# Splitting the row-broadcast of the RMS-norm factors into two queued tasks, for both norms

A Trainium2 kernel in Tile, reviewed for correctness before it was run.

## The reference

~~~python
import jax, jax.numpy as jnp
from jax import lax
import numpy as np
D_MODEL = 2048
BATCH = 1
SEQ = 256
DEPTH = 1
FOX_HEADS = 8
FOX_HD = 128
FOX_WIDTH = FOX_HEADS * FOX_HD
Q_BLOCK = 128
MLSTM_HEADS = 4
MLSTM_DQK = 128
MLSTM_DV = 256
MLSTM_QK_WIDTH = MLSTM_HEADS * MLSTM_DQK
MLSTM_V_WIDTH = MLSTM_HEADS * MLSTM_DV
MLSTM_CHUNK = 64
D_FF = 5632
CONV_W = 3
EPS = 1e-6
OFF_FQ = 0
OFF_FK = OFF_FQ + FOX_WIDTH
OFF_FV = OFF_FK + FOX_WIDTH
OFF_FF = OFF_FV + FOX_WIDTH
OFF_MQ = OFF_FF + FOX_HEADS
OFF_MK = OFF_MQ + MLSTM_QK_WIDTH
OFF_MV = OFF_MK + MLSTM_QK_WIDTH
OFF_MO = OFF_MV + MLSTM_V_WIDTH
OFF_MI = OFF_MO + MLSTM_V_WIDTH
OFF_MF = OFF_MI + MLSTM_HEADS
OFF_GA = OFF_MF + MLSTM_HEADS
OFF_GM = OFF_GA + D_MODEL
D_IN = OFF_GM + D_MODEL
kernel_name = "hybrid_fox_mlstm_convffn"
def rmsnorm(x, g):
    x32 = x.astype(jnp.float32)
    y = x32 * lax.rsqrt(jnp.mean(x32 * x32, axis=-1, keepdims=True) + EPS)
    return (y * g.astype(jnp.float32)).astype(x.dtype)
def forgetting_attention(q, k, v, log_f):
    B, S, H, D = q.shape
    F = jnp.cumsum(log_f, axis=1).transpose(0, 2, 1)
    scale = D ** -0.5
    outs = []
    for blk in range(S // Q_BLOCK):
        q0, q1 = blk * Q_BLOCK, (blk + 1) * Q_BLOCK
        qb = q[:, q0:q1].astype(jnp.float32)
        kb = k[:, :q1].astype(jnp.float32)
        vb = v[:, :q1]
        logits = jnp.einsum('bqhd,bkhd->bhqk', qb, kb) * scale
        logits = logits + F[:, :, q0:q1, None] - F[:, :, None, :q1]
        q_pos = q0 + jnp.arange(Q_BLOCK)
        k_pos = jnp.arange(q1)
        causal = k_pos[None, :] <= q_pos[:, None]
        logits = jnp.where(causal, logits, -jnp.inf)
        p = jax.nn.softmax(logits, axis=-1)
        outs.append(jnp.einsum('bhqk,bkhd->bqhd', p.astype(vb.dtype), vb))
    return jnp.concatenate(outs, axis=1)
def mlstm_chunkwise(q, k, v, i_pre, log_f):
    B, S, H, DK = q.shape
    DV = v.shape[-1]
    L = MLSTM_CHUNK
    NC = S // L
    f32 = jnp.float32
    def chunks(a):
        return a.astype(f32).reshape(B, NC, L, H, a.shape[-1]).transpose(1, 0, 3, 2, 4)
    def gchunks(a):
        return a.astype(f32).reshape(B, NC, L, H).transpose(1, 0, 3, 2)
    qc = chunks(q) * (DK ** -0.5)
    kc, vc = chunks(k), chunks(v)
    ic, fc = gchunks(i_pre), gchunks(log_f)
    causal = jnp.tril(jnp.ones((L, L), dtype=bool))
    def step(carry, inp):
        C, n, m = carry
        qt, kt, vt, it, ft = inp
        b = jnp.cumsum(ft, axis=-1)
        dlog = b[..., :, None] - b[..., None, :] + it[..., None, :]
        dlog = jnp.where(causal, dlog, -jnp.inf)
        inter = b + m[..., None]
        m_row = jnp.maximum(inter, dlog.max(axis=-1))
        s = jnp.einsum('bhtd,bhsd->bhts', qt, kt) * jnp.exp(dlog - m_row[..., None])
        inter_w = jnp.exp(inter - m_row)
        num = inter_w[..., None] * jnp.einsum('bhtd,bhde->bhte', qt, C) + jnp.einsum('bhts,bhse->bhte', s, vt)
        den = inter_w * jnp.einsum('bhtd,bhd->bht', qt, n) + s.sum(axis=-1)
        h = num / jnp.maximum(jnp.abs(den), jnp.exp(-m_row))[..., None]
        bL = b[..., -1]
        w_log = bL[..., None] - b + it
        m_new = jnp.maximum(bL + m, w_log.max(axis=-1))
        decay = jnp.exp(bL + m - m_new)
        ws = jnp.exp(w_log - m_new[..., None])
        C_new = decay[..., None, None] * C + jnp.einsum('bhs,bhsd,bhse->bhde', ws, kt, vt)
        n_new = decay[..., None] * n + jnp.einsum('bhs,bhsd->bhd', ws, kt)
        return (C_new, n_new, m_new), h
    init = (jnp.zeros((B, H, DK, DV), f32), jnp.zeros((B, H, DK), f32), jnp.zeros((B, H), f32))
    _, hs = lax.scan(step, init, (qc, kc, vc, ic, fc))
    return hs.transpose(1, 0, 3, 2, 4).reshape(B, S, H, DV).astype(v.dtype)
def causal_dwconv(u, w, b):
    S = u.shape[1]
    up = jnp.pad(u, ((0, 0), (CONV_W - 1, 0), (0, 0)))
    out = b
    for j in range(CONV_W):
        out = out + up[:, j:j + S] * w[j]
    return out
def setup_inputs(seed: int = 0) -> dict:
    key = jax.random.key(seed)
    ks = jax.random.split(key, 20)
    nrm = lambda k, shape, s: jax.random.normal(k, shape, jnp.float32) * s
    L = DEPTH
    return {
        "x": nrm(ks[0], (BATCH, SEQ, D_MODEL), 1.0),
        "norm1_g": 1.0 + nrm(ks[1], (L, D_MODEL), 0.1),
        "w_in": nrm(ks[2], (L, D_MODEL, D_IN), D_MODEL ** -0.5),
        "fox_f_bias": jnp.linspace(1.0, 4.0, FOX_HEADS, dtype=jnp.float32)[None] + nrm(ks[3], (L, FOX_HEADS), 0.1),
        "q_norm_g": 1.0 + nrm(ks[4], (L, FOX_HD), 0.1),
        "k_norm_g": 1.0 + nrm(ks[5], (L, FOX_HD), 0.1),
        "m_i_bias": nrm(ks[6], (L, MLSTM_HEADS), 0.1),
        "m_f_bias": jnp.linspace(3.0, 6.0, MLSTM_HEADS, dtype=jnp.float32)[None] + nrm(ks[7], (L, MLSTM_HEADS), 0.1),
        "m_norm_g": 1.0 + nrm(ks[8], (L, MLSTM_HEADS, MLSTM_DV), 0.1),
        "w_proj_a": nrm(ks[9], (L, FOX_WIDTH, D_MODEL), FOX_WIDTH ** -0.5),
        "w_proj_m": nrm(ks[10], (L, MLSTM_V_WIDTH, D_MODEL), MLSTM_V_WIDTH ** -0.5),
        "w_out": nrm(ks[11], (L, D_MODEL, D_MODEL), D_MODEL ** -0.5),
        "norm2_g": 1.0 + nrm(ks[12], (L, D_MODEL), 0.1),
        "w_up": nrm(ks[13], (L, D_MODEL, 2 * D_FF), D_MODEL ** -0.5),
        "conv_w": nrm(ks[14], (L, CONV_W, 2 * D_FF), CONV_W ** -0.5),
        "conv_b": nrm(ks[15], (L, 2 * D_FF), 0.02),
        "w_down": nrm(ks[16], (L, D_FF, D_MODEL), D_FF ** -0.5),
    }
def reference(x, norm1_g, w_in, fox_f_bias, q_norm_g, k_norm_g, m_i_bias, m_f_bias,
              m_norm_g, w_proj_a, w_proj_m, w_out, norm2_g, w_up, conv_w, conv_b, w_down):
    B, S, _ = x.shape
    for l in range(DEPTH):
        h = rmsnorm(x, norm1_g[l])
        z = jnp.einsum('bsd,de->bse', h, w_in[l])
        fq = rmsnorm(z[..., OFF_FQ:OFF_FK].reshape(B, S, FOX_HEADS, FOX_HD), q_norm_g[l])
        fk = rmsnorm(z[..., OFF_FK:OFF_FV].reshape(B, S, FOX_HEADS, FOX_HD), k_norm_g[l])
        fv = z[..., OFF_FV:OFF_FF].reshape(B, S, FOX_HEADS, FOX_HD)
        f_logf = jax.nn.log_sigmoid((z[..., OFF_FF:OFF_MQ] + fox_f_bias[l]).astype(jnp.float32))
        a_out = forgetting_attention(fq, fk, fv, f_logf).reshape(B, S, FOX_WIDTH)
        mq = z[..., OFF_MQ:OFF_MK].reshape(B, S, MLSTM_HEADS, MLSTM_DQK)
        mk = z[..., OFF_MK:OFF_MV].reshape(B, S, MLSTM_HEADS, MLSTM_DQK)
        mv = z[..., OFF_MV:OFF_MO].reshape(B, S, MLSTM_HEADS, MLSTM_DV)
        m_o = jax.nn.sigmoid(z[..., OFF_MO:OFF_MI]).reshape(B, S, MLSTM_HEADS, MLSTM_DV)
        m_ipre = (z[..., OFF_MI:OFF_MF] + m_i_bias[l]).astype(jnp.float32)
        m_logf = jax.nn.log_sigmoid((z[..., OFF_MF:OFF_GA] + m_f_bias[l]).astype(jnp.float32))
        hm = mlstm_chunkwise(mq, mk, mv, m_ipre, m_logf)
        m_out = (rmsnorm(hm, m_norm_g[l]) * m_o).reshape(B, S, MLSTM_V_WIDTH)
        g_a = jax.nn.sigmoid(z[..., OFF_GA:OFF_GM])
        g_m = jax.nn.sigmoid(z[..., OFF_GM:D_IN])
        merged = (g_a * jnp.einsum('bse,ed->bsd', a_out, w_proj_a[l])
                  + g_m * jnp.einsum('bse,ed->bsd', m_out, w_proj_m[l]))
        x = x + jnp.einsum('bsd,de->bse', merged, w_out[l])
        h2 = rmsnorm(x, norm2_g[l])
        u = causal_dwconv(jnp.einsum('bsd,df->bsf', h2, w_up[l]), conv_w[l], conv_b[l])
        u_gate, u_val = u[..., :D_FF], u[..., D_FF:]
        x = x + jnp.einsum('bsf,fd->bsd', jax.nn.silu(u_gate) * u_val, w_down[l])
    return x
_drawn_inputs = setup_inputs
def setup_inputs(seed=0):
    import zlib
    import numpy as np
    out = dict(_drawn_inputs(seed))
    spreads = {}
    factors = {'q_norm_g': 3.284, 'k_norm_g': 2.945, 'm_i_bias': 200.0, 'conv_b': 4.05}
    for name, (base, spread) in spreads.items():
        noise = np.random.default_rng([zlib.crc32(name.encode()), seed]).standard_normal(out[name].shape)
        drawn = base * np.exp(spread * noise) if base else spread * noise
        out[name] = __import__('jax').numpy.asarray(drawn.astype(out[name].dtype))
    for name, factor in factors.items():
        out[name] = (out[name] * factor).astype(out[name].dtype)
    return out
~~~

## The kernel before

This version passed the check below.

~~~python
from contextlib import ExitStack
import numpy as np
import concourse.bass as bass
import concourse.tile as tile
from concourse import mybir
from concourse._compat import with_exitstack
from concourse.masks import make_causal_mask, make_identity, make_upper_triangular
F32 = mybir.dt.float32
F32R = mybir.dt.float32r
BF16 = mybir.dt.bfloat16
AF = mybir.ActivationFunctionType
ALU = mybir.AluOpType
AX = mybir.AxisListType
P = 128
D = 2048
S = 256
KD = D // P
FH, FD = 8, 128
MH, MDK, MDV = 4, 128, 256
FOXW = FH * FD
MW = MH * MDV
DFF = 5632
NF = DFF // P
EPS = 1e-6
BIG = 1e30
NG = 16
MOG = (348, 346, 346)
V_PAIRS = "pSpSpSpp"
G_PAIRS = "pSpSpSpp"
WO_PAIRS = "pSpSpSpp"
Y_PAIRS = "p" + "Sp" * 10 + "p"
N_S = Y_PAIRS.count("S")
PROJ = ("w_proj_a", "w_proj_m")
P_ORDER = ((0, 0), (0, 1), (0, 2), (1, 0), (0, 3), (1, 1), (1, 2), (1, 3))
C_G1, C_G2, C_QG, C_KG, C_MG, C_CONV = 0, 16, 32, 33, 34, 42
CST = C_CONV + 2 * NF * 4
class Lazy:
    def __init__(self, f):
        self.f = f
    def __getitem__(self, i):
        return self.f(i)
@with_exitstack
def trunk(ctx: ExitStack, tc: tile.TileContext, a):
    nc = tc.nc
    const = ctx.enter_context(tc.tile_pool(name="const", bufs=1))
    wpool = ctx.enter_context(tc.tile_pool(name="wpool", bufs=3))
    big = ctx.enter_context(tc.tile_pool(name="big", bufs=1))
    work = ctx.enter_context(tc.tile_pool(name="work", bufs=2))
    dram = ctx.enter_context(tc.tile_pool(name="dram", bufs=1, space=bass.MemoryType.DRAM))
    psacc = ctx.enter_context(tc.tile_pool(name="psacc", bufs=4, space=bass.MemoryType.PSUM))
    psaux = ctx.enter_context(tc.tile_pool(name="psaux", bufs=4, space=bass.MemoryType.PSUM))
    def acc_tile(name):
        return psacc.tile([P, 512], F32, tag="acc", name=name)
    def aux_tile(name):
        return psaux.tile([P, 512], F32, tag="aux", name=name)
    def a8(name, shape, dtype=F32):
        return big.tile([P, *shape], dtype, tag="a8", bufs=14, name=name)
    def scratch(name, shape, tag="w2k", bufs=4):
        return work.tile(shape, F32, tag=tag, bufs=bufs, name=name)
    def junk_tile(n):
        return work.tile([P, 512], BF16, tag="junk", bufs=1, name="junk")[:, :n]
    def small(name, shape, bufs=4):
        return work.tile(shape, F32, tag=f"s_{name}", bufs=bufs, name=name)
    chunks, subs_of = [], []
    def add_chunk(ap, n, pieces=("whole", "whole")):
        subs_of.extend((len(chunks), i, kind) for i, kind in enumerate(pieces))
        chunks.append((ap, n, ap.tensor.name))
    def add_b(ap, n):
        for i in range(ap.shape[0]):
            add_chunk(ap[i], 4 * n)
    for i in range(8):
        add_chunk(a["w_mog0"][i], 2 * (MOG[0] + MOG[1]))
    add_b(a["w_mog1"], MOG[2])
    def add_pairs(ap, patterns):
        for i, kind in enumerate("".join(patterns)):
            pieces = ("b", "b21", "t13", "t24") if kind == "S" else ("whole", "whole")
            add_chunk(ap[i], 2048, pieces)
    add_b(a["w_fox"], 512)
    add_pairs(a["w_v"], [V_PAIRS] * 2)
    add_b(a["w_mqk"], 512)
    add_pairs(a["w_g"], [G_PAIRS] * 4)
    add_b(a["w_p"], 512)
    add_pairs(a["w_out"], [WO_PAIRS] * 2)
    n = len(subs_of)
    add_b(a["w_up"], 512)
    subs_of[n + 1], subs_of[n + 2] = subs_of[n + 2], subs_of[n + 1]
    add_pairs(a["w_dn"], [Y_PAIRS] * 2)
    raws, subs, s_tiles, last_of = {}, {}, {"of": None}, {}
    n_chunk = len(chunks)
    def load_chunk(i, part=None):
        if i >= n_chunk or (i in raws and part != 1):
            return
        src, n, _ = chunks[i]
        if i not in raws:
            raws[i] = wpool.tile([P, 2048], F32, tag="raw", bufs=3, name=f"raw{i}")
        c = slice(0, n) if part is None else slice(part * n // 2, (part + 1) * n // 2)
        nc.sync.dma_start(raws[i][:, c], src[:, c])
    def split_sub(j):
        if j >= len(subs_of) or j in subs:
            return
        i, s, kind = subs_of[j]
        load_chunk(i)
        if j < KD:
            put(hT[j][:, 0, :], hT[j][:, 1, :], xT[j], cst[:, C_G1 + j : C_G1 + j + 1])
        n = 512 if kind == "b21" else chunks[i][1] // 2
        raw, sums = raws[i], s_tiles.get("sums")
        if kind == "whole":
            src = raw[:, s * n : (s + 1) * n]
        elif kind == "b":
            src = raw[:, 512:1536]
            if s_tiles["of"] != chunks[i][2]:
                s_tiles["of"] = chunks[i][2]
                s_tiles["sums"] = a8(f"sums{i}", [2048])
            sums = s_tiles["sums"]
            with tc.issue_after(last_of["wl"].ins):
                nc.vector.tensor_tensor(
                    sums[:, :1024].rearrange("p (i c) -> p i c", i=2),
                    raw[:, :512].unsqueeze(1).to_broadcast([P, 2, 512]),
                    src.rearrange("p (i c) -> p i c", i=2), ALU.subtract,
                )
        elif kind == "b21":
            src = raw[:, 1536:]
            nc.vector.tensor_tensor(sums[:, 1024:1536], raw[:, 1024:1536], sums[:, :512], ALU.subtract)
        elif kind == "t13":
            src = sums[:, :1024]
            nc.vector.tensor_tensor(sums[:, 1536:], raw[:, 1536:], sums[:, 1024:1536], ALU.subtract)
        else:
            src = sums[:, 1024:]
        wh = wpool.tile([P, 1024], F32R, tag="wh", bufs=4, name=f"wh{j}")
        wl = wpool.tile([P, 1024], F32R, tag="wl", bufs=4, name=f"wl{j}")
        nc.scalar.activation(wh[:, :n], src, AF.Copy)
        last_of["wl"] = nc.vector.tensor_tensor(
            wl[:, :n], src, wh[:, :n].bitcast(F32), ALU.subtract
        )
        subs[j] = (wh[:, :n], wl[:, :n])
    state = {"sub": 0}
    def next_sub(ahead=2):
        j = state["sub"]
        state["sub"] = j + 1
        i = subs_of[j][0]
        for c in range(i, i + 3):
            load_chunk(c)
        for q in range(j, j + ahead):
            split_sub(q)
        return subs.pop(j)
    tasks, soon = [], []
    def run_tasks(n):
        if n and soon:
            soon.pop(0)()
        for _ in range(min(n, len(tasks))):
            tasks.pop(0)()
    def put(hi, lo, src, scale=None):
        if scale is None:
            nc.scalar.activation(hi, src, AF.Copy)
            return nc.vector.tensor_tensor(lo, src, hi.bitcast(F32), ALU.subtract)
        else:
            nc.scalar.activation(hi, src, AF.Copy, scale=scale)
            nc.vector.scalar_tensor_tensor(
                out=lo, in0=src, scalar=scale, in1=hi.bitcast(F32), op0=ALU.mult, op1=ALU.subtract
            )
    def operand(name, n=KD):
        ts = [a8(f"{name}{i}", [4, 2, S], F32R) for i in range((n + 3) // 4)]
        return [ts[k // 4][:, k % 4] for k in range(n)], [
            ts[m // 2][:, 2 * (m % 2) : 2 * (m % 2) + 2] for m in range(n // 2)
        ]
    def put_pair(pair, src):
        return put(pair[:, :, 0, :], pair[:, :, 1, :], src.rearrange("p (k s) -> p k s", k=2))
    def put_sums(src, dst, keep):
        a11, a21, a12, a22 = (src[:, i * P : (i + 1) * P] for i in range(4))
        n = 4 if keep else 3
        sv = scratch("sv", [P, n * P])
        s2, s3, s4 = (sv[:, i * P : (i + 1) * P] for i in range(3))
        s1 = sv[:, 3 * P :] if keep else a21
        nc.vector.tensor_tensor(s3, a21, a11, ALU.subtract)
        nc.vector.tensor_tensor(s1, a21, a22, ALU.add)
        nc.vector.tensor_tensor(s2, s1, a11, ALU.subtract)
        nc.vector.tensor_tensor(s4, a12, s2, ALU.subtract)
        put(dst[0], dst[1], sv)
    def mm(out, lhsT, rhs, start, stop):
        last_of["mm"] = nc.tensor.matmul(out, lhsT, rhs, start=start, stop=stop)
    def product_b(outs, act, k, wh, wl, first, last):
        for tok in range(2):
            t = slice(tok * P, (tok + 1) * P)
            for o, w in zip(outs[tok], wh):
                mm(o, act[k][:, 1, t], w, first, False)
            for o, w in zip(outs[tok], wh):
                mm(o, act[k][:, 0, t], w, False, False)
            for o, w in zip(outs[tok], wl):
                mm(o, act[k][:, 0, t], w, False, last)
    def block_b(name, act, n_k, n, k0=0, per_chunk=1, per_sub=0, pool=acc_tile):
        outs = [[pool(f"{name}_{tok}")[:, :n]] for tok in range(2)]
        for k in range(0, n_k, 2):
            wh, wl = next_sub()
            for q in range(2):
                ws = slice(q * n, (q + 1) * n)
                product_b(
                    outs, act, k0 + k + q, [wh[:, ws]], [wl[:, ws]],
                    k + q == 0, k + q == n_k - 1,
                )
            run_tasks(per_sub + per_chunk * (k % 4 == 2))
        return [o[0] for o in outs]
    def products_a(z, act, ks, wh, wl, first, last):
        for q in range(0, len(ks), 2):
            two = [(slice(i * P, (i + 1) * P), act[ks[i]]) for i in (q, q + 1)]
            for i, (ws, x) in enumerate(two):
                mm(z, wh[:, ws], x.rearrange("p l s -> p (l s)"), first and q + i == 0, False)
            for i, (ws, x) in enumerate(two):
                mm(z[:, :S], wl[:, ws], x[:, 0, :], False, last and q + i == len(ks) - 1)
    def half_a(z, act, s, tasks_per_sub=1):
        wh, wl = next_sub()
        products_a(z, act, range(8 * s, 8 * s + 8), wh, wl, s == 0, s == 1)
        run_tasks(tasks_per_sub)
    def block_a(name, act, tasks_per_sub=1, pool=acc_tile):
        z = pool(name)
        for s in range(2):
            half_a(z, act, s, tasks_per_sub)
        return z
    def like(x, y):
        return x if len(y.shape) == 2 else x.rearrange("p (h e) -> p h e", h=y.shape[1])
    def s_block(name, pairs, s_ops, pattern, pools, dst, add=True, per_piece=0):
        q = [[pools[0](f"{name}q{tok}{h}") for h in range(2)] for tok in range(2)]
        ps, late, left = {}, [], pattern.count("S")
        n_s = left
        def prod(out, x, w, c, first, last):
            wh, wl = w[0][:, c * 512 : (c + 1) * 512], w[1][:, c * 512 : (c + 1) * 512]
            mm(out, x[1], wh, first, False)
            mm(out, x[0], wh, False, False)
            mm(out, x[0], wl, False, last)
        def piece():
            w = next_sub(4)
            for _ in range(min(2, len(late))):
                late.pop(0)()
            run_tasks(per_piece)
            return w
        def tt(o, x, y):
            late.append(lambda: nc.vector.tensor_tensor(o, x, y, ALU.add))
        for m, kind in enumerate(pattern):
            def op(i, tok):
                t = slice(tok * P, (tok + 1) * P)
                return pairs[m][:, i, 0, t], pairs[m][:, i, 1, t]
            if kind == "p":
                last = m == len(pattern) - 1
                ws = [piece(), piece()] if last else []
                todo = (
                    [(i, tok, h) for h in range(2) for tok in range(2) for i in range(2)] if last
                    else [(i, tok, h) for i in range(2) for h in range(2) for tok in range(2)]
                )
                for i, tok, h in todo:
                    if i == len(ws):
                        ws.append(piece())
                    prod(q[tok][h], op(i, tok), ws[i], 1 - h, m == 0 and i == 0, last and i == 1)
                continue
            first, last = left == n_s, left == 1
            left -= 1
            s1, s2, s3, s4 = s_ops[m]
            w = piece()
            if first:
                ps = {i: pools[1](f"{name}p{i}") for i in (1, 5, 7, 6)}
            prod(ps[1], op(0, 0), w, 0, first, last)
            prod(q[0][1], s4, w, 1, False, False)
            prod(q[0][0], op(1, 0), piece(), 0, False, False)
            w = piece()
            prod(ps[5], s1, w, 0, first, last)
            prod(ps[7], s3, w, 1, first, last)
            w = piece()
            prod(ps[6], s2, w, 0, first, last)
            prod(q[1][0], op(1, 1), w, 1, False, False)
            if not last:
                continue
            c11, c12, c21, c22 = (dst(tok, h) for tok in range(2) for h in range(2))
            ps = {i: like(x, c11) for i, x in ps.items()}
            u2 = like(scratch("u2", [P, 512]), c11)
            if add:
                u3 = scratch("u3", [P, 512])
                late.append(lambda: nc.scalar.activation(u2, ps[1], AF.Copy))
                tt(c11, c11, ps[1])
                tt(u2, u2, ps[6])
                tt(u3, u2, ps[7])
                tt(u2, u2, ps[5])
                tt(c21, c21, u3)
                tt(u3, u3, ps[5])
                tt(c12, c12, u2)
                tt(c22, c22, u3)
            else:
                late.append(lambda: nc.scalar.activation(c11, ps[1], AF.Copy))
                tt(u2, c11, ps[6])
                tt(c21, u2, ps[7])
                tt(c12, u2, ps[5])
                tt(c22, c21, ps[5])
        for f in late:
            f()
        return q
    def halves_added(z):
        t = scratch("sum", [P, S], tag="u1k", bufs=5)
        nc.scalar.activation(t, z[:, S:], AF.Copy)
        nc.vector.tensor_tensor(t, t, z[:, :S], ALU.add)
        return t
    cst = const.tile([P, CST], F32, name="cst")
    rows = const.tile([P, NG], F32, name="rows")
    nc.scalar.dma_start(cst[:, :C_CONV], a["cst"][:, :C_CONV])
    xts = [a8(f"xT{i}", [8, S]) for i in range(2)]
    xT = [xts[k // 8][:, k % 8] for k in range(KD)]
    hT, hT_pairs = operand("hT")
    def load_first(i):
        nc.sync.dma_start(
            xts[i // 4][:, 2 * (i % 4) : 2 * (i % 4) + 2, :], a["xT"][:, 2 * i : 2 * i + 2, :]
        )
        load_chunk(i, 0)
        load_chunk(i, 1)
    for i in range(4):
        load_first(i)
    warm = scratch("warm", [P, 512]).bitcast(BF16)[:, :512]
    nc.vector.memset(warm, 0.0)
    ps_warm = aux_tile("ps_warm")
    for _ in range(9):
        nc.tensor.matmul(ps_warm, warm[:, :P], warm, start=True, stop=True)
    first = small("first", [P, 1], 1)
    nc.vector.memset(first, 0.0)
    nc.scalar.activation(first, first, AF.Square)
    ident = const.tile([P, P], F32, name="ident")
    identb = const.tile([P, P], BF16, name="identb")
    upper = const.tile([P, P], F32, name="upper")
    ones = const.tile([P, P], F32, name="ones")
    mhalf = const.tile([P, 8], F32, name="mhalf")
    mask_qk = const.tile([P, P], BF16, name="mask_qk")
    mask_st = const.tile([P, P], BF16, name="mask_st")
    sel = const.tile([3 * 32, FH, P], BF16, name="sel")
    nFT = const.tile([3 * 32, S], BF16, name="nFT")
    MT = const.tile([3 * 32, S], BF16, name="MT")
    def when_there(x):
        return nc.gpsimd.tensor_copy(mhalf[:, :1], x[:, :1].bitcast(F32))
    def make_constants():
        nc.gpsimd.memset(mhalf, -0.5)
        make_identity(nc, ident)
        nc.gpsimd.memset(ones, 1.0)
        make_upper_triangular(nc, upper)
        make_identity(nc, identb)
        make_causal_mask(nc, mask_qk, mask_val=-BIG)
        nc.gpsimd.memset(mask_st, 0.0)
        nc.gpsimd.affine_select(
            out=mask_st, in_=mask_st, compare_op=ALU.is_ge, fill=BIG, base=0, pattern=[[1, P]],
            channel_multiplier=-1,
        )
        nc.gpsimd.memset(MT, 0.0)
        nc.gpsimd.memset(sel, 0.0)
        for i in range(3):
            nc.gpsimd.affine_select(
                out=sel, in_=sel, compare_op=ALU.not_equal, fill=1.0, base=-32 * i,
                pattern=[[-1, FH], [0, P]], channel_multiplier=1,
            )
    def bf16_parts(parts, rest):
        for i, p in enumerate(parts):
            nc.vector.tensor_copy(p, rest)
            if i < 2:
                nc.vector.tensor_tensor(rest, rest, p, ALU.subtract)
    def rsqrt_mean(out, ss, n, tmp):
        nc.vector.tensor_scalar(tmp, ss, 1.0 / n, EPS, ALU.mult, ALU.add)
        nc.gpsimd.tensor_tensor(out, tmp, mhalf[:, : out.shape[1]], ALU.pow)
    rb = const.tile([P, S], F32, name="rb")
    r1, r2 = const.tile([P, 2], F32, name="r1"), const.tile([P, 2], F32, name="r2")
    def add_squares(ss, x):
        nc.scalar.activation(junk_tile(512), x, AF.Square, accum_out=ss)
    def norm(r, ss, n):
        t, v = small("ss", [P, 2], 1), small("v", [P, 2], 1)
        nc.vector.tensor_reduce(t, ss, AX.X, ALU.add)
        rsqrt_mean(r, t, n, v)
    def as_rows(r):
        dg = scratch("dg", [P, S], tag="u1k", bufs=5)
        for tok in range(2):
            nc.vector.tensor_scalar_mul(dg[:, tok * P : (tok + 1) * P], ident, r[:, tok : tok + 1])
        ps = aux_tile("ps_rb")
        mm(ps[:, :S], ones, dg, True, True)
        nc.scalar.activation(rb, ps[:, :S], AF.Copy)
    og = a8("og", [2, MW])
    g16 = const.tile([P, 2, NG], F32, name="g16")
    def gate_evac(z, n, at, c0):
        for tok in range(2):
            r = r1[:, tok : tok + 1]
            if c0:
                nc.vector.scalar_tensor_tensor(
                    out=g16[:, tok, :], in0=z[tok][:, :NG], scalar=r, in1=rows, op0=ALU.mult,
                    op1=ALU.add,
                )
            nc.scalar.activation(og[:, tok, at : at + n - c0], z[tok][:, c0:n], AF.Sigmoid, scale=r)
    xt = [a8(f"xt{tok}", [D]) for tok in range(2)]
    ss1 = const.tile([P, 2, 4], F32, name="ss1")
    z = [[acc_tile(f"mog{c}_{tok}")[:, :n] for c, n in enumerate(MOG[:2])] for tok in range(2)]
    for k in range(KD):
        wh, wl = next_sub()
        for i in range(4, 8) if k == 0 else ():
            load_first(i)
        cols = [slice(0, MOG[0]), slice(MOG[0], MOG[0] + MOG[1])]
        product_b(z, hT, k, [wh[:, c] for c in cols], [wl[:, c] for c in cols], k == 0, k == KD - 1)
        if k == 5:
            with tc.issue_after(when_there(hT[6][:, 1, :]).ins):
                for tok in range(2):
                    nc.gpsimd.dma_start(xt[tok], a["x"][tok * P : (tok + 1) * P, :])
                make_constants()
        if k >= KD // 2:
            tok, q = divmod(k - KD // 2, 4)
            add_squares(ss1[:, tok, q : q + 1], xt[tok][:, q * 512 : (q + 1) * 512])
    nc.gpsimd.dma_start(rows, a["rows"].partition_broadcast(P))
    nc.gpsimd.dma_start(cst[:, C_CONV:], a["cst"][:, C_CONV:])
    tasks.extend([lambda: norm(r1, ss1, D), lambda: as_rows(r1)])
    z2 = block_b("mog2", hT, KD, MOG[2], pool=aux_tile)
    gate_evac([x[0] for x in z], MOG[0], 0, NG)
    gate_evac([x[1] for x in z], MOG[1], MOG[0] - NG, 0)
    gate_evac(z2, MOG[2], MOG[0] + MOG[1] - NG, 0)
    at4 = const.tile([P, 2, MH], F32, name="at4")
    em = const.tile([P, 2, MH], F32, name="em")
    logf = const.tile([P, 2, 12], F32, name="logf")
    Fs = const.tile([P, 2, 12], F32, name="Fs")
    aT, rowM = small("aT", [MH, S], 1), small("rowM", [MH, S], 1)
    def gates_a():
        x = g16[:, :, :12]
        e, u, l, c = (small(n, [P, 2, 12], 1) for n in ("ge", "gu", "gl", "gc"))
        nc.vector.scalar_tensor_tensor(
            out=c, in0=x, scalar=-1.0, in1=x, op0=ALU.mult, op1=ALU.min
        )
        nc.scalar.activation(e, c, AF.Exp)
        nc.vector.tensor_scalar_add(u, e, 1.0)
        nc.scalar.activation(l, u, AF.Ln)
        nc.vector.scalar_tensor_tensor(
            out=c, in0=u, scalar=-1.0, in1=e, op0=ALU.add, op1=ALU.subtract
        )
        nc.vector.reciprocal(u, u)
        nc.vector.tensor_tensor(c, c, u, ALU.mult)
        nc.vector.tensor_tensor(l, l, c, ALU.subtract)
        nc.vector.scalar_tensor_tensor(
            out=logf, in0=x, scalar=0.0, in1=l, op0=ALU.min, op1=ALU.subtract
        )
    def gates_b():
        ps = aux_tile("ps_F")
        mm(ps[:, 0:12], upper, logf[:, 0, :], True, True)
        mm(ps[:, 12:24], ones, logf[:, 0, :], True, False)
        mm(ps[:, 12:24], upper, logf[:, 1, :], False, True)
        nc.vector.tensor_copy(Fs.rearrange("p t c -> p (t c)"), ps[:, :24])
        nF, parts = small("nF", [P, 2, FH], 1), small("parts", [P, 2, 3, 32], 1)
        partb = work.tile([P, 3, 2, FH], BF16, tag="partb", bufs=1, name="partb")
        nc.vector.tensor_scalar_mul(nF, Fs[:, :, :FH], -1.0)
        bf16_parts([partb[:, i] for i in range(3)], nF)
        nc.gpsimd.memset(parts, 0.0)
        for i in range(3):
            nc.vector.tensor_copy(parts[:, :, i, :FH], partb[:, i])
        nc.vector.tensor_tensor(at4, g16[:, :, 12:16], Fs[:, :, FH:12], ALU.subtract)
        psn, psa = aux_tile("ps_nF"), aux_tile("ps_a")
        for tok in range(2):
            t = slice(tok * P, (tok + 1) * P)
            mm(psn[: 3 * 32, t], parts[:, tok].rearrange("p i h -> p (i h)"), ident, True, True)
            mm(psa[:MH, t], at4[:, tok, :], ident, True, True)
        nc.vector.tensor_copy(nFT, psn[: 3 * 32, :S])
        nc.vector.tensor_copy(aT, psa[:MH, :S])
        nc.vector.tensor_tensor_scan(rowM, aT, aT, 0.0, ALU.max, ALU.max)
    def gates_c():
        ps = aux_tile("ps_M")
        for tok in range(2):
            mm(ps[:, tok * MH : (tok + 1) * MH], rowM[:, tok * P : (tok + 1) * P],
               ident[:MH, :MH], True, True)
        bf16_parts([MT[32 * i : 32 * i + MH, :] for i in range(3)], rowM)
        m = small("m", [P, 2, MH], 1)
        nc.vector.tensor_tensor(
            m, Fs[:, :, FH:12], ps[:, : 2 * MH].rearrange("p (t h) -> p t h", h=MH), ALU.add
        )
        nc.scalar.activation(em, m, AF.Exp, scale=-1.0)
    tasks.extend([gates_a, gates_b, gates_c])
    qT, kT = a8("qT", [FH, S]), a8("kT", [FH, S])
    def transpose4(src, name):
        ps = aux_tile(name)
        for i in range(4):
            nc.tensor.transpose(ps[:, i * P : (i + 1) * P], src[:, i * P : (i + 1) * P], ident)
        return ps.rearrange("p (i s) -> p i s", i=4)
    def qk_evac(z, dst, b, gcol, scale, name):
        for tok in range(2):
            r = r1[:, tok : tok + 1]
            ss, v, c = (small(n, [P, 4]) for n in ("qss", "qv", "qc"))
            for i in range(4):
                junk = junk_tile(P)
                nc.scalar.activation(
                    junk, z[tok][:, i * P : (i + 1) * P], AF.Square, scale=r,
                    accum_out=ss[:, i : i + 1],
                )
            rsqrt_mean(c, ss, FD, v)
            nc.vector.tensor_scalar_mul(c, c, r)
            qn = scratch("qn", [P, 512])
            nc.vector.tensor_tensor(
                qn.rearrange("p (i d) -> p i d", i=4), z[tok].rearrange("p (i d) -> p i d", i=4),
                c.unsqueeze(2).to_broadcast([P, 4, FD]), ALU.mult,
            )
            def finish(tok=tok, qn=qn):
                ps = transpose4(qn, f"ps_{name}{b}{tok}")
                g = cst[:, gcol : gcol + 1]
                out = dst[:, 4 * b : 4 * b + 4, tok * P : (tok + 1) * P]
                nc.vector.tensor_scalar(out, ps, g, scale, ALU.mult, ALU.mult)
            soon.append(finish)
    hN, hN_pairs = operand("hN")
    n_sums = [m for m, kind in enumerate(V_PAIRS) if kind == "S"]
    n_ops = {}
    def whole(pair):
        v = scratch("gv", [P, 2, S])
        nc.vector.tensor_tensor(
            v, pair[:, :, 0, :].bitcast(F32), pair[:, :, 1, :].bitcast(F32), ALU.add
        )
        return v
    def normalised(m):
        v = whole(hT_pairs[m])
        nc.vector.tensor_tensor(v, v, rb.unsqueeze(1).to_broadcast([P, 2, S]), ALU.mult)
        put_pair(hN_pairs[m], v.rearrange("p k s -> p (k s)"))
    def sums(m):
        i = n_sums.index(m)
        if i % 2 == 0:
            n_ops["tile"] = a8(f"ns{i}", [2, 2, 512], F32R)
        t, v = n_ops["tile"][:, i % 2], whole(hN_pairs[m])
        put_sums(v.rearrange("p k s -> p (k s)"), (t[:, 0], t[:, 1]), True)
        n_ops[m] = [
            (t[:, 0, c * P : (c + 1) * P], t[:, 1, c * P : (c + 1) * P]) for c in (3, 0, 1, 2)
        ]
    def s_values(name, dst, pools):
        q = s_block(name, hN_pairs, n_ops, V_PAIRS, pools, dst, False)
        for h in range(2):
            for tok in range(2):
                v = dst(tok, h)
                nc.vector.tensor_tensor(v, v, like(q[tok][h], v), ALU.add)
    tasks.extend([lambda m=m: normalised(m) for m in range(KD // 2)])
    tasks.extend([lambda m=m: sums(m) for m in n_sums])
    for b in range(2):
        qk_evac(block_b(f"fq{b}", hT, KD, 512), qT, b, C_QG, FD**-0.5, "q")
    for b, pool in enumerate((acc_tile, aux_tile)):
        qk_evac(block_b(f"fk{b}", hT, KD, 512, pool=pool), kT, b, C_KG, 1.0, "k")
    run_tasks(len(tasks))
    fv = a8("fv", [2, FOXW])
    s_values("fv", lambda tok, h: fv[:, tok, h * 512 : (h + 1) * 512], (acc_tile, aux_tile))
    mv = big.tile([P, 2, MH, MDV + 2], F32, tag="mv", name="mv")
    nc.gpsimd.memset(mv[:, :, :, MDV:], 1.0)
    s_values("mv", lambda tok, h: mv[:, tok, 2 * h : 2 * h + 2, :MDV], (aux_tile, acc_tile))
    mqkT = a8("mqkT", [2, MH, S])
    mqT, mkT = mqkT[:, 0], mqkT[:, 1]
    am, _ = operand("am")
    live = {}
    def fox0(h):
        ps = aux_tile(f"ps_s{h}")
        for q0, n, o in ((0, P, 0), (P, S, P)):
            out = ps[:, o : o + n]
            mm(out, qT[:, h, q0 : q0 + P], kT[:, h, :n], True, False)
            mm(out, sel[:, h, :], nFT[:, :n], False, False)
            mm(ps[:, o + q0 : o + q0 + P], identb, mask_qk, False, True)
        live["s", h] = ps
    def fox1(h):
        ps = live.pop(("s", h))
        p = scratch("p", [P, 512])
        nm, sm = small("nm", [P, 2]), small("sm", [P, 2])
        for i, sl in enumerate((slice(0, P), slice(P, P + S))):
            nc.vector.tensor_reduce(nm[:, i : i + 1], ps[:, sl], AX.X, ALU.max, negate=True)
            nc.scalar.activation(
                p[:, sl], ps[:, sl], AF.Exp, bias=nm[:, i : i + 1], accum_out=sm[:, i : i + 1]
            )
        nc.vector.reciprocal(sm, sm)
        for i, sl in enumerate((slice(0, P), slice(P, P + S))):
            nc.vector.tensor_scalar_mul(p[:, sl], p[:, sl], sm[:, i : i + 1])
        live["p", h] = p
    def fox2(h):
        p = live.pop(("p", h))
        ps = aux_tile(f"ps_t{h}")
        for i in range(3):
            nc.tensor.transpose(ps[:, i * P : (i + 1) * P], p[:, i * P : (i + 1) * P], ident)
        pT = scratch("pT", [P, 512])
        nc.vector.tensor_copy(pT[:, P : 2 * P], ps[:, P : 2 * P])
        nc.vector.tensor_copy(pT[:, 0:P], ps[:, 0:P])
        nc.vector.tensor_copy(pT[:, 2 * P : 3 * P], ps[:, 2 * P : 3 * P])
        live["pT", h] = pT
    def fox3(h):
        pT = live.pop(("pT", h))
        ps = aux_tile(f"ps_o{h}")
        e = slice(h * FD, (h + 1) * FD)
        mm(ps[:, :S], fv[:, 0, e], pT[:, :S], True, False)
        mm(ps[:, P:S], fv[:, 1, e], pT[:, S : S + P], False, True)
        put(am[h][:, 0, :], am[h][:, 1, :], ps[:, :S])
    def pipelined(stages, n):
        for t in range(n + len(stages) - 1):
            for i in range(len(stages) - 1, -1, -1):
                if 0 <= t - i < n:
                    tasks.append(lambda f=stages[i], h=t - i: f(h))
    pipelined((fox0, fox1, fox2, fox3), FH)
    for dst, scale, name in ((mqT, MDK**-0.5, "mq"), (mkT, 1.0, "mk")):
        for h in range(MH):
            z = block_a(f"{name}{h}", hN, 2)
            t = scratch("sum", [P, S], tag="u1k", bufs=5)
            nc.scalar.activation(t, z[:, S:], AF.Copy, scale=scale)
            nc.vector.scalar_tensor_tensor(
                out=dst[:, h, :], in0=z[:, :S], scalar=scale, in1=t, op0=ALU.mult, op1=ALU.add
            )
    def ml0(h):
        ps, pm = aux_tile(f"ps_ks{h}"), aux_tile(f"ps_km{h}")
        for s0, n, o in ((0, S, 0), (P, P, S)):
            mm(ps[:, o : o + n], mkT[:, h, s0 : s0 + P], mqT[:, h, s0 : s0 + n], True, True)
            mm(pm[:, o : o + n], sel[:, h, :], MT[:, s0 : s0 + n], True, False)
            mm(pm[:, o : o + P], identb, mask_st, False, True)
        live["ks", h] = (ps, pm)
    def ml1(h):
        ps, pm = live.pop(("ks", h))
        w = scratch("wt", [P, 512])
        for i, sl in enumerate((slice(0, S), slice(S, S + P))):
            nc.scalar.activation(
                w[:, sl], pm[:, sl], AF.Exp, bias=at4[:, i, h : h + 1], scale=-1.0
            )
        nc.vector.tensor_tensor(w[:, : S + P], w[:, : S + P], ps[:, : S + P], ALU.mult)
        live["wt", h] = w
    def ml2(h):
        w = live.pop(("wt", h))
        n = MDV + 2
        out = [aux_tile(f"ps_n{h}{tok}") for tok in range(2)]
        mm(out[0][:, :n], w[:, :P], mv[:, 0, h, :], True, True)
        mm(out[1][:, :n], w[:, P:S], mv[:, 0, h, :], True, False)
        mm(out[1][:, :n], w[:, S : S + P], mv[:, 1, h, :], False, True)
        live["n", h] = out
    def ml3(h):
        out = live.pop(("n", h))
        dn, ss, v, c = (small(n, [P, 2]) for n in ("dn", "nss", "nv", "nc"))
        mo = scratch("mo", [P, 512])
        for tok in range(2):
            t = slice(tok, tok + 1)
            den = out[tok][:, MDV : MDV + 1]
            nc.vector.tensor_copy(v[:, t], den)
        nc.vector.scalar_tensor_tensor(
            out=dn, in0=v, scalar=-1.0, in1=v, op0=ALU.mult, op1=ALU.max
        )
        nc.vector.tensor_tensor(dn, dn, em[:, :, h], ALU.max)
        nc.vector.reciprocal(dn, dn)
        for tok in range(2):
            t = slice(tok, tok + 1)
            junk = junk_tile(MDV)
            nc.scalar.activation(
                junk, out[tok][:, :MDV], AF.Square, scale=dn[:, t], accum_out=ss[:, t]
            )
        rsqrt_mean(c, ss, MDV, v)
        nc.vector.tensor_tensor(c, c, dn, ALU.mult)
        for tok in range(2):
            nc.vector.scalar_tensor_tensor(
                out=mo[:, tok * MDV : (tok + 1) * MDV], in0=out[tok][:, :MDV],
                scalar=c[:, tok : tok + 1], in1=og[:, tok, h * MDV : (h + 1) * MDV],
                op0=ALU.mult, op1=ALU.mult,
            )
        live["mo", h] = mo
    def ml4(h):
        mo = live.pop(("mo", h))
        ps = aux_tile(f"ps_mt{h}")
        for tok in range(2):
            for i in range(2):
                nc.tensor.transpose(
                    ps[:, i * S + tok * P : i * S + (tok + 1) * P],
                    mo[:, tok * MDV + i * P : tok * MDV + (i + 1) * P], ident,
                )
        for i in range(2):
            c, k = C_MG + 2 * h + i, FH + 2 * h + i
            put(am[k][:, 0, :], am[k][:, 1, :], ps[:, i * S : (i + 1) * S], cst[:, c : c + 1])
    gates = []
    for b in range(4):
        gt = a8(f"gate{b}", [2, 1024])
        pools = (acc_tile, aux_tile) if b % 2 == 0 else (aux_tile, acc_tile)
        dst = lambda tok, h, gt=gt: gt[:, tok, h * 512 : (h + 1) * 512]
        q = s_block(f"g{b}", hN_pairs, n_ops, G_PAIRS, pools, dst, False)
        for h in range(2):
            for tok in range(2):
                v, z = dst(tok, h), q[tok][h]
                nc.vector.tensor_tensor(v, v, z, ALU.add)
                nc.scalar.activation(v, v, AF.Sigmoid)
        gates.append(gt)
    mT, mT_pairs = operand("mT")
    wo_sums = [m for m, kind in enumerate(WO_PAIRS) if kind == "S"]
    wo_tile = a8("ws", [2, 2, 3 * P], F32R)
    wo_tiles = [wo_tile[:, 0], wo_tile[:, 1], big.tile([P, 2, 3 * P], F32R, tag="mv", name="ws2")]
    wo_ops = {}
    def merged_pair(m, ms):
        ps = (aux_tile if m < 6 else acc_tile)(f"ps_m{m}")
        for i in range(2):
            for tok in range(2):
                c = (2 * m + i) % 4 * P
                nc.tensor.transpose(
                    ps[:, i * S + tok * P : i * S + (tok + 1) * P], ms[tok][:, c : c + P], ident
                )
        if m not in wo_sums:
            put_pair(mT_pairs[m], ps)
            return
        v = scratch("mv", [P, 512])
        nc.scalar.activation(v, ps, AF.Copy)
        t = wo_tiles[wo_sums.index(m)]
        put_sums(v, (t[:, 0], t[:, 1]), False)
        put_pair(mT_pairs[m], v)
        wo_ops[m] = [(mT_pairs[m][:, 0, 0, P:], mT_pairs[m][:, 0, 1, P:])] + [
            (t[:, 0, c * P : (c + 1) * P], t[:, 1, c * P : (c + 1) * P]) for c in range(3)
        ]
    pipelined((ml0, ml1, ml2, ml3, ml4), MH)
    tasks[-1:-1] = [lambda: None] * 4
    merged = [mg[:, b, tok] for mg in [a8(f"mg{b}", [2, 2, 512]) for b in (0, 2)] for b in (0, 1)
              for tok in range(2)]
    for g, b in P_ORDER:
        ms = merged[2 * b : 2 * b + 2]
        c = slice(b % 2 * 512, (b % 2 + 1) * 512)
        first = P_ORDER.index((g, b)) < 3
        z = block_b(f"p{g}{b}", am, 8, 512, k0=8 * g, per_chunk=not first, per_sub=2 * first)
        if (g, b) == P_ORDER[2]:
            run_tasks(len(tasks))
        for tok in range(2):
            gt = gates[2 * g + b // 2][:, tok, c]
            if g == 0:
                nc.vector.tensor_tensor(ms[tok], z[tok], gt, ALU.mult)
            else:
                t = scratch("mt", [P, 512])
                nc.vector.tensor_tensor(t, z[tok], gt, ALU.mult)
                nc.vector.tensor_tensor(ms[tok], ms[tok], t, ALU.add)
        if g:
            tasks.extend([lambda m=m, ms=ms: merged_pair(m, ms) for m in (2 * b, 2 * b + 1)])
    x2 = [a8(f"x2{tok}", [D]) for tok in range(2)]
    xs = dram.tile([P, 2, D], F32, name="xs")
    for tok in range(2):
        nc.gpsimd.dma_start(x2[tok], a["x"][tok * P : (tok + 1) * P, :])
    h2, _ = operand("h2")
    ss2 = const.tile([P, 2, 4], F32, name="ss2")
    def transposed(k):
        ps = (aux_tile if k < KD // 2 else acc_tile)(f"ps_h{k}")
        for i in range(2):
            for tok in range(2):
                nc.tensor.transpose(
                    ps[:, i * S + tok * P : i * S + (tok + 1) * P],
                    x2[tok][:, (k + i) * P : (k + i + 1) * P], ident,
                )
        for i in range(2):
            c = C_G2 + k + i
            put(h2[k + i][:, 0, :], h2[k + i][:, 1, :], ps[:, i * S : (i + 1) * S], cst[:, c : c + 1])
    for b in range(2):
        pools = (aux_tile, acc_tile) if b == 0 else (acc_tile, aux_tile)
        dst = lambda tok, h, b=b: x2[tok][:, b * 1024 + h * 512 : b * 1024 + (h + 1) * 512]
        if b == 1:
            late_tasks = list(tasks)
            tasks.clear()
        q = s_block(f"wo{b}", mT_pairs, wo_ops, WO_PAIRS, pools, dst, True, 1 - b)
        if b == 1:
            for f in late_tasks:
                f()
        for h in range(2):
            for tok in range(2):
                v = dst(tok, h)
                nc.vector.tensor_tensor(v, v, q[tok][h], ALU.add)
                add_squares(ss2[:, tok, 2 * b + h : 2 * b + h + 1], v)
        for tok in range(2):
            c = slice(b * 1024, (b + 1) * 1024)
            nc.gpsimd.dma_start(xs[:, tok, c], x2[tok][:, c])
        tasks.extend([lambda k=k: transposed(k) for k in range(8 * b, 8 * b + 8, 2)])
    g_tiles, g_pairs = operand("ghl", NF)
    s_dram = dram.tile([P, N_S * 6 * P], F32R, name="s_dram")
    ubuf = [const.tile([P, S + 2], F32, name=f"u{i}") for i in range(3)]
    for u in ubuf:
        nc.gpsimd.memset(u[:, :2], 0.0)
    def up_evac(f, z):
        u = ubuf[f % 3]
        t = halves_added(z)
        nc.vector.tensor_tensor(u[:, 2:], t, rb, ALU.mult)
        w = [cst[:, C_CONV + 4 * f + i : C_CONV + 4 * f + i + 1] for i in range(4)]
        t = scratch("t", [P, S], tag="u1k", bufs=5)
        nc.scalar.activation(t, u[:, 2:], AF.Identity, scale=w[2], bias=w[3])
        for i in (1, 0):
            nc.vector.scalar_tensor_tensor(
                out=t, in0=u[:, i : i + S], scalar=w[i], in1=t, op0=ALU.mult, op1=ALU.add
            )
        return t
    ups = [aux_tile(f"up{i}") for i in range(2)]
    half_a(ups[0], h2, 0, 2)
    tasks.extend([lambda: norm(r2, ss2, D), lambda: as_rows(r2)])
    half_a(ups[1], h2, 0, 2)
    half_a(ups[0], h2, 1)
    half_a(ups[1], h2, 1)
    n_s = 0
    for j in range(NF):
        for i in range(2):
            z = ups[i] if j == 0 else block_a(f"up{2 * j + i}", h2, 1, aux_tile)
            t = up_evac(2 * j + i, z)
            if i == 0:
                sg = scratch("sg", [P, S], tag="u1k", bufs=5)
                nc.scalar.activation(sg, t, AF.Silu)
        if j % 2 == 0:
            gv = scratch("gv", [P, 512])
        nc.vector.tensor_tensor(gv[:, (j % 2) * S : (j % 2 + 1) * S], sg, t, ALU.mult)
        if j % 2 == 0:
            continue
        m = j // 2
        if Y_PAIRS[m] == "S":
            se = big.tile([P, 2, 3 * P], F32R, tag="mv", name=f"se{m}")
            put_sums(gv, (se[:, 0], se[:, 1]), False)
            nc.gpsimd.dma_start(
                s_dram[:, n_s * 6 * P : (n_s + 1) * 6 * P], se.rearrange("p l c -> p (l c)")
            )
            n_s += 1
        put_pair(g_pairs[m], gv)
    s_pos = [m for m, kind in enumerate(Y_PAIRS) if kind == "S"]
    ring = []
    def load_sums():
        i = len(ring) % (N_S // 2) * 12 * P
        if len(ring) < N_S:
            ring.append(a8(f"s_ops{len(ring)}", [12 * P], F32R))
            nc.gpsimd.dma_start(ring[-1], s_dram[:, i : i + 12 * P])
    def sums_of(b, m):
        g, (r, i) = g_pairs[m], divmod(s_pos.index(m) + b * N_S, 2)
        if i == 0:
            load_sums()
        at = [ring[r][:, q * P : (q + 1) * P] for q in range(6 * i, 6 * i + 6)]
        return [(g[:, 0, 0, P:], g[:, 0, 1, P:])] + [(at[c], at[3 + c]) for c in range(3)]
    load_sums()
    for b in range(2):
        pools = (acc_tile, aux_tile) if b == 0 else (aux_tile, acc_tile)
        xr = big.tile([P, 2, 1024], F32, tag="mv", name=f"xr{b}")
        c0 = b * 1024
        nc.gpsimd.dma_start(xr, xs[:, :, c0 : c0 + 1024])
        dst = lambda tok, h, xr=xr: xr[:, tok, h * 512 : (h + 1) * 512]
        y_ops = Lazy(lambda m, b=b: sums_of(b, m))
        q = s_block(f"y{b}", g_pairs, y_ops, Y_PAIRS, pools, dst)
        for h in range(2):
            for tok in range(2):
                v = dst(tok, h)
                nc.vector.tensor_tensor(v, v, q[tok][h], ALU.add)
                c = c0 + h * 512
                nc.sync.dma_start(a["out"][tok * P : (tok + 1) * P, c : c + 512], v)
def _blocks(w, n, kt=4):
    k, cols = w.shape
    w = w.reshape(k // (kt * P), kt, P, cols // n, n).transpose(3, 0, 2, 1, 4)
    return np.ascontiguousarray(w).reshape(-1, P, kt * n)
def _pairs(w):
    k, n = w.shape
    w = w.reshape(k // (2 * P), 2, P, n // 1024, 2, 512)[:, :, :, :, ::-1]
    return np.ascontiguousarray(w.transpose(3, 0, 2, 1, 4, 5)).reshape(-1, P, 2048)
def _layout(i):
    w_in = np.asarray(i["w_in"])[0]
    o = np.cumsum([0, FOXW, FOXW, FOXW, FH, MH * MDK, MH * MDK, MW, MW, MH, MH, D, D])
    part = [w_in[:, o[n] : o[n + 1]] for n in range(12)]
    fq, fk, fv, ff, mq, mk, mv, mo, mi, mf, ga, gm = part
    mog = np.concatenate([ff, mf, mi, mo], axis=1)
    x = np.asarray(i["x"])[0]
    kp = lambda v: np.asarray(v).reshape(-1, P).T
    w_up = np.asarray(i["w_up"])[0]
    halves = lambda w: np.stack(
        [w[..., :DFF].reshape(*w.shape[:-1], NF, P), w[..., DFF:].reshape(*w.shape[:-1], NF, P)],
        axis=-2,
    ).reshape(*w.shape[:-1], 2 * DFF)
    conv = np.concatenate([np.asarray(i["conv_w"])[0], np.asarray(i["conv_b"])], axis=0)
    conv = halves(conv).reshape(4, 2 * NF, P).transpose(2, 1, 0).reshape(P, -1)
    cst = np.concatenate(
        [kp(i["norm1_g"]), kp(i["norm2_g"]), kp(i["q_norm_g"]), kp(i["k_norm_g"]),
         kp(i["m_norm_g"]), conv], axis=1
    )
    rows = np.concatenate(
        [np.asarray(i[n]).reshape(1, -1) for n in ("fox_f_bias", "m_f_bias", "m_i_bias")],
        axis=1,
    )
    return {
        "x": x,
        "xT": x.reshape(S, KD, P).transpose(2, 1, 0),
        "cst": cst,
        "rows": rows,
        "w_mog0": _blocks(mog[:, : MOG[0] + MOG[1]], MOG[0] + MOG[1], kt=2),
        "w_mog1": _blocks(mog[:, MOG[0] + MOG[1] :], MOG[2]),
        "w_fox": _blocks(np.concatenate([fq, fk], axis=1), 512),
        "w_v": _pairs(np.concatenate([fv, mv], axis=1)),
        "w_mqk": _blocks(np.concatenate([mq, mk], axis=1), P, kt=KD),
        "w_g": _pairs(np.concatenate([ga, gm], axis=1)),
        "w_p": np.concatenate(
            [_blocks(np.asarray(i[PROJ[g]])[0], 512).reshape(4, 2, P, -1)[b] for g, b in P_ORDER]
        ),
        "w_out": _pairs(np.asarray(i["w_out"])[0]),
        "w_up": _blocks(halves(w_up), P, kt=KD),
        "w_dn": _pairs(np.asarray(i["w_down"])[0]),
    }
def kernel(**inputs):
    import concourse.bacc as bacc
    from concourse.bass_utils import run_bass_kernel_spmd
    nc = bacc.Bacc("TRN2", target_bir_lowering=False, num_devices=1)
    arrays, aps = {}, {}
    for name, v in _layout(inputs).items():
        v = np.ascontiguousarray(v)
        arrays[f"in_{name}"] = v
        aps[name] = nc.dram_tensor(
            f"in_{name}", v.shape, mybir.dt.from_np(v.dtype), kind="ExternalInput"
        ).ap()
    aps["out"] = nc.dram_tensor("out_y", (S, D), F32, kind="ExternalOutput").ap()
    with tile.TileContext(nc) as tc:
        trunk(tc, aps)
    r = run_bass_kernel_spmd(nc, [arrays], core_ids=[0])
    return np.ascontiguousarray(r.results[0]["out_y"]).reshape(1, S, D)
~~~

## The change

The helper that turns a per-token norm factor into a broadcast row (`as_rows`) is cut in two. One task builds the diagonal matrix on the Vector engine, and a later task runs the all-ones matmul and copies the result to `rb`. The Vector work is queued behind the latest weight split with `tc.issue_after`, so it does not delay the weights. Other matmuls can then sit between the two parts, so TensorE need not wait for the diagonal.

~~~diff
--- before.py
+++ after.py
@@ -365,13 +365,18 @@
         nc.vector.tensor_reduce(t, ss, AX.X, ALU.add)
         rsqrt_mean(r, t, n, v)
     def as_rows(r):
         dg = scratch("dg", [P, S], tag="u1k", bufs=5)
-        for tok in range(2):
-            nc.vector.tensor_scalar_mul(dg[:, tok * P : (tok + 1) * P], ident, r[:, tok : tok + 1])
-        ps = aux_tile("ps_rb")
-        mm(ps[:, :S], ones, dg, True, True)
-        nc.scalar.activation(rb, ps[:, :S], AF.Copy)
+        def diagonal():
+            with tc.issue_after(last_of["wl"].ins):
+                for tok in range(2):
+                    t = slice(tok * P, (tok + 1) * P)
+                    nc.vector.tensor_scalar_mul(dg[:, t], ident, r[:, tok : tok + 1])
+        def spread():
+            ps = aux_tile("ps_rb")
+            mm(ps[:, :S], ones, dg, True, True)
+            nc.scalar.activation(rb, ps[:, :S], AF.Copy)
+        return diagonal, spread
     og = a8("og", [2, MW])
     g16 = const.tile([P, 2, NG], F32, name="g16")
     def gate_evac(z, n, at, c0):
         for tok in range(2):
@@ -400,9 +405,9 @@
             tok, q = divmod(k - KD // 2, 4)
             add_squares(ss1[:, tok, q : q + 1], xt[tok][:, q * 512 : (q + 1) * 512])
     nc.gpsimd.dma_start(rows, a["rows"].partition_broadcast(P))
     nc.gpsimd.dma_start(cst[:, C_CONV:], a["cst"][:, C_CONV:])
-    tasks.extend([lambda: norm(r1, ss1, D), lambda: as_rows(r1)])
+    tasks.extend([lambda: norm(r1, ss1, D), *as_rows(r1)])
     z2 = block_b("mog2", hT, KD, MOG[2], pool=aux_tile)
     gate_evac([x[0] for x in z], MOG[0], 0, NG)
     gate_evac([x[1] for x in z], MOG[1], MOG[0] - NG, 0)
     gate_evac(z2, MOG[2], MOG[0] + MOG[1] - NG, 0)
@@ -763,9 +768,9 @@
             )
         return t
     ups = [aux_tile(f"up{i}") for i in range(2)]
     half_a(ups[0], h2, 0, 2)
-    tasks.extend([lambda: norm(r2, ss2, D), lambda: as_rows(r2)])
+    tasks.extend([lambda: norm(r2, ss2, D), *as_rows(r2)])
     half_a(ups[1], h2, 0, 2)
     half_a(ups[0], h2, 1)
     half_a(ups[1], h2, 1)
     n_s = 0
~~~

## The check

The check is the build for the chip, then a run in the instruction-level simulator with its race detector on. The run must end, and the outputs must be finite and agree with the reference within bounds. The ways it can end:

A. it passes
B. a data race: two accesses to the same memory (SBUF, PSUM or DRAM) that nothing orders, a PSUM bank conflict among them
C. a semaphore race: a wait that different increments can meet, or an increment or clear that is not ordered with a wait and can change what the wait sees
D. deadlock or hang: instructions wait on each other for ever, whether the build finds the cycle, the simulator stops, or the run times out
E. NaN or inf turns up in an output or on the way
F. wrong values: finite, but they differ from the reference by more than the check allows
G. a read of memory that was never written or still holds another tile's data, or an access out of bounds
H. the build refuses the kernel: no space, an operand or instruction that the hardware rules do not allow, or a check of the builder such as low-precision accumulation
I. the chip stops the program with an error

## The review, before the run

**Task counts, first norm.** The queue is empty before `tasks.extend([lambda: norm(r1, ss1, D), *as_rows(r1)])`. `block_b("mog2", ...)` calls `run_tasks(per_sub + per_chunk * (k % 4 == 2))`, which fires one task at each of k = 2, 6, 10 and 14. Three tasks fit in four places: norm at 2, diagonal at 6, spread at 10. `r1` is ready before `gate_evac`, and `rb` before any `normalised` task. Safe.

**Task counts, second norm.** After the `wo` loop the queue holds `transposed(8)`, `(10)`, `(12)` and `(14)`, because `late_tasks` already took 0 to 6.
- `half_a(ups[0], h2, 0, 2)` runs 8 and 10.
- The extend then leaves [12, 14, norm, diagonal, spread], which is five tasks where there used to be four.
- `half_a(ups[1], h2, 0, 2)` runs 12 and 14.
- `half_a(ups[0], h2, 1)` runs norm.
- `half_a(ups[1], h2, 1)` runs diagonal.

The available runs are 2 + 1 + 1 = 4, so spread is still queued when the `j` loop starts. `soon` is long empty, and its entries are extra to the count, so it cannot help.

At j = 0 the code takes `z = ups[i] if j == 0 else block_a(...)`, so no `run_tasks` happens there. `up_evac(0, z)` and `up_evac(1, z)` go straight to `nc.vector.tensor_tensor(u[:, 2:], t, rb, ALU.mult)`. The last traced write of `rb` at that point is the first norm's `nc.scalar.activation(rb, ps[:, :S], AF.Copy)`. Spread runs only inside the first half of `block_a("up2", ...)`, so f = 2 onwards is right and f = 0 and 1 are scaled by r1.

**Size of the error.** r1 is near 1 for unit-variance `x`. `x2` adds the merged branch, with an added variance of roughly 0.2 to 0.3, so r2 is near 0.9. Gate and value of 128 of the 5632 channels are about 10% too large, and their product is 20 to 25% off. Through `w_down` this is about sqrt(128/5632) × 0.25 ≈ 0.04 of the FFN term, or an absolute error near 0.02 on outputs of order 1. Every token and column is touched. The kernel carries hi/lo float32r operands and three-product matmuls, which implies much tighter bounds than a percent.

**Ordering of `rb`.** Tile follows the trace order. The two early reads come before spread's write, so the write waits for them. The reads are ordered after the first write. No race is left for the detector, and the bytes are written and finite, so this is neither NaN nor an uninitialised read.

**`dg` slot.** `scratch("dg", ...)` is now called when the tasks are queued, but the slot is taken at the write in `diagonal`. In the second use `dg` stays live across j = 0 with up to five more `u1k` tiles on five slots (two `sum`, two `t`, `sg`). The first `sum` is free after its multiply. Even if the last tile had to wait for `dg`, spread's matmul needs only `dg` and a PSUM slot. The up2 matmuls ahead of it use weights split earlier. No cycle.

**`issue_after`.** `last_of["wl"]` is read when `diagonal` runs and names an earlier Vector instruction. Besides its own inputs (`wh` and the weight chunk), that `wl` write waits only for older matmuls through its four slots. The same construct is already used in `split_sub`.

**PSUM.** `ps_rb` is a whole aux tile in its own bank. The Trainium skill's "PSUM — Partial Sum Buffer" says a starting matmul clears accumulation bits over its bank, and no open group shares this one. Aux tiles live at that moment are at most up0, up1, up2 and `ps_rb`, four of four, with up0 and up1 already having their readers traced.

**Closures.** `dg` and `r` are bound per `as_rows` call, and the `tok` loop runs inside `diagonal`, so there is no late-binding fault. Slices and shapes match the old code.

The least trustworthy place is the hand-off from the four `half_a(ups...)` calls to `up_evac` at j = 0.

A 3%, B 1%, C 0.5%, D 2%, E 0.5%, F 91%, G 1%, H 0.5%, I 0.5%.

Forecast: F

## The result

The version gave wrong values.

~~~text
output 0 (1, 256, 2048): relative error 2.170e-02 (under 2e-2 is asked for); farthest at (0, 3, 27): -2.2649953365325928 for -2.0060815811157227
~~~

## The repair

A later version passed the same check. Against the failing version:

~~~diff
--- before.py
+++ after.py
@@ -768,7 +768,7 @@
             )
         return t
     ups = [aux_tile(f"up{i}") for i in range(2)]
-    half_a(ups[0], h2, 0, 2)
+    half_a(ups[0], h2, 0, 3)
     tasks.extend([lambda: norm(r2, ss2, D), *as_rows(r2)])
     half_a(ups[1], h2, 0, 2)
     half_a(ups[0], h2, 1)
~~~

## Why

**Fault.** The cut turned one task into two, but the number of places that run tasks before `rb` is needed stayed the same. The old `as_rows(r2)` was one queue entry. `*as_rows(r2)` adds two, `diagonal` and `spread`.

After the `wo` loop the queue holds four `transposed` tasks (k = 8, 10, 12, 14).

- `half_a(ups[0], h2, 0, 2)` runs two of them.
- The extend then leaves [12, 14, norm, diagonal, spread], which is five entries.
- The next three calls, `half_a(ups[1], h2, 0, 2)`, `half_a(ups[0], h2, 1)` and `half_a(ups[1], h2, 1)`, run 2 + 1 + 1 = 4.

Before the change there were four entries for those four runs, so there was no spare place.

`spread`, the only one of the three that writes `rb`, is left over. At j = 0 the line `z = ups[i] if j == 0 else block_a(...)` runs no tasks. So `up_evac(0, ...)` and `up_evac(1, ...)` are traced with `nc.vector.tensor_tensor(u[:, 2:], t, rb, ALU.mult)` while `rb` still holds the row of r1. `spread` is run in the first half of `block_a` for `up2`, so f = 2 onwards gets r2.

Tile keeps the code order: the two early reads come before the second write of `rb`. Nothing races, and the value read is finite. It is simply the first norm's factor.

**Size.** f = 0 and 1 are gate and value of channels 0–127, so 128 of 5632 channels are wrong. x2 is expected to have more variance than x, so r1 should exceed r2. A rough estimate:

- An FFN term of standard deviation about 0.6 against outputs of about 1.3, times sqrt(128/5632) ≈ 0.15, gives 0.07.
- An error of 25 to 40% in the gate–value product then gives about 1.7e-2 to 2.8e-2.

The tool's `2.170e-02` lies in that range and only just exceeds `2e-2`.

**Repair.** The single changed line is `half_a(ups[0], h2, 0, 3)`. Three transposes now run before the extend. That leaves [14, norm, diagonal, spread], four entries for the same four runs, so `spread` falls at the end of the fourth `half_a`, before the j loop. `transposed(14)` still comes before `half_a(ups[0], h2, 1)`, which needs `h2[8]` to `h2[15]`. This cures the order; it does not hide the error. There is again no spare place.

**Not involved.** The first norm's site is sound: three tasks in four places (k = 2, 6, 10, 14), and the repair leaves it alone. `tc.issue_after`, the early call of `scratch("dg", ...)` and the split itself stay in the version that passed.

**Not settled.** The tool does not define its relative error, and no run prints `rb` or isolates the 128 channels. No run shows why the worst element lies at token 3.

## On a chip

The chip should give wrong numbers of the same kind with no error raised, since the instructions are ordered so that the two multiplies read `rb` before its second write. This rests on the code order; no chip run is shown.

## The review in hindsight

The forecast was right, and the step that decided it was the count: five queued entries against "2 + 1 + 1 = 4" runs, followed by the remark that j = 0 runs no task. The repair changes exactly that count.

One step was weaker than it looked. To turn a small error into a failure, the review wrote that the hi/lo operands imply "much tighter bounds than a percent". The bound was not printed, and it turned out to be 2e-2, which the error passed by less than a tenth. The review's own typical error, near 0.02 on outputs of order 1, sits at that bound. With its figure of 25% for the product, the rough estimate above gives a relative error of about 1.7e-2, which is under the bound.

The review's 10% for each factor lies near the low end of its own range: a variance of 0.2 to 0.3 allows r1/r2 up to about 1.14. The product scales with both gate and value, and silu of a positive gate grows somewhat faster than linearly, so 30% or more was possible. The letter was sound; 91% claimed more margin than had been worked out.

## What to carry to other kernels

When work is handed out from a queue at fixed places, splitting one task into several uses up places. Recount entries against runs up to the first reader of the result, at every call site, since one site may have slack and another none.

A buffer reused for a second value, as `rb` is here, can make a late write silent: the reader gets the older finite value, and a framework that follows code order sees nothing wrong.

Such an error may touch few channels, so work out its size against the bound before trusting that a check would catch it.
